# A change to a kernel

A Trainium2 kernel in Tile for eight cores. Each change is traced through the code before it is run; then its result is given, and at the end why.

## The inputs

From the reference program:

~~~python
D_MODEL = 1024
BATCH = 1
SEQ = 1024
DEPTH = 2
N_MIXERS = 2
N_A_LAYERS = (DEPTH + 1) // 2
N_B_LAYERS = DEPTH // 2
HGRN_EXPAND = 128
HGRN_HEADS = D_MODEL // HGRN_EXPAND
HGRN_HEAD_K = HGRN_EXPAND
HGRN_HEAD_V = D_MODEL // HGRN_HEADS
HGRN_CHUNK = 32
CONV_WIDTH = 31
D_FF = 4 * D_MODEL
DEEPNORM_ALPHA = (2.0 * DEPTH) ** 0.25
DEEPNORM_BETA = (8.0 * DEPTH) ** -0.25
LN_EPS = 1e-5
RMS_EPS = 1e-6
GATE_EPS = 1e-6
kernel_name = "hgrn2_conformer_interleaved_deepnorm"
_drawn_inputs = setup_float32
def setup_float32(seed: int = 0) -> dict:
    key = jax.random.key(0)
    ks = jax.random.split(key, 20)
    D, F, K = D_MODEL, D_FF, CONV_WIDTH
    beta = DEEPNORM_BETA
    def nrm(k, shape, scale):
        return jax.random.normal(k, shape, jnp.float32) * scale
    x = nrm(ks[0], (BATCH, SEQ, D), 1.0)
    ln_mix_g = 1.0 + nrm(ks[1], (DEPTH, D), 0.02)
    ln_mix_b = nrm(ks[2], (DEPTH, D), 0.02)
    ln_ffn_g = 1.0 + nrm(ks[3], (DEPTH, D), 0.02)
    ln_ffn_b = nrm(ks[4], (DEPTH, D), 0.02)
    ffn_w1 = nrm(ks[5], (DEPTH, D, F), D ** -0.5 * beta)
    ffn_w2 = nrm(ks[6], (DEPTH, F, D), F ** -0.5 * beta)
    col_scale = jnp.concatenate([jnp.ones((2 * D,), jnp.float32), jnp.full((D,), beta, jnp.float32),
                                 jnp.ones((D,), jnp.float32)])
    a_w_in = nrm(ks[7], (N_A_LAYERS, D, 4 * D), D ** -0.5) * col_scale
    a_lb_logits = nrm(ks[8], (N_A_LAYERS, D), 0.5)
    a_norm_g = 1.0 + nrm(ks[9], (N_A_LAYERS, D), 0.02)
    a_w_out = nrm(ks[10], (N_A_LAYERS, D, D), D ** -0.5 * beta)
    b_w_pw1 = nrm(ks[11], (N_B_LAYERS, D, 2 * D), D ** -0.5)
    b_b_pw1 = nrm(ks[12], (N_B_LAYERS, 2 * D), 0.02)
    b_w_dw = nrm(ks[13], (N_B_LAYERS, K, D), K ** -0.5)
    b_b_dw = nrm(ks[14], (N_B_LAYERS, D), 0.02)
    b_ln_g = 1.0 + nrm(ks[15], (N_B_LAYERS, D), 0.02)
    b_ln_b = nrm(ks[16], (N_B_LAYERS, D), 0.02)
    b_w_pw2 = nrm(ks[17], (N_B_LAYERS, D, D), D ** -0.5 * beta)
    b_b_pw2 = nrm(ks[18], (N_B_LAYERS, D), 0.02)
    return {"x": x, "ln_mix_g": ln_mix_g, "ln_mix_b": ln_mix_b, "ln_ffn_g": ln_ffn_g, "ln_ffn_b": ln_ffn_b,
            "ffn_w1": ffn_w1, "ffn_w2": ffn_w2,
            "a_w_in": a_w_in, "a_lb_logits": a_lb_logits, "a_norm_g": a_norm_g, "a_w_out": a_w_out,
            "b_w_pw1": b_w_pw1, "b_b_pw1": b_b_pw1, "b_w_dw": b_w_dw, "b_b_dw": b_b_dw,
            "b_ln_g": b_ln_g, "b_ln_b": b_ln_b, "b_w_pw2": b_w_pw2, "b_b_pw2": b_b_pw2}
def setup_float32(seed=0):
    import zlib
    import numpy as np
    out = dict(_drawn_inputs(seed))
    spreads = {}
    factors = {'a_norm_g': 8.0,
     'b_b_pw1': 8.0,
     'b_b_dw': 7.133,
     'b_ln_g': 8.0,
     'b_ln_b': 8.0,
     'b_b_pw2': 4.16}
    for name, (base, spread) in spreads.items():
        noise = np.random.default_rng([zlib.crc32(name.encode()), seed]).standard_normal(out[name].shape)
        drawn = base * np.exp(spread * noise) if base else spread * noise
        out[name] = __import__('jax').numpy.asarray(drawn.astype(out[name].dtype))
    for name, factor in factors.items():
        out[name] = (out[name] * factor).astype(out[name].dtype)
    return out
def setup_inputs():
    return {k: jnp.asarray(v).astype(jnp.bfloat16) for k, v in setup_float32(0).items()}
~~~

## The kernel

This version passes the check below.

~~~python
import math
import concourse.bass as bass
from concourse import mybir
from concourse.libnrt import ArmIdentity, get_dma_mask_from_physical
BF = mybir.dt.bfloat16
F32 = mybir.dt.float32
AF = mybir.ActivationFunctionType
ALU = mybir.AluOpType
ET = mybir.EngineType
RG = [list(range(8))]
P = 128
KD = 8
ALPHA = math.sqrt(2.0)
IA = 1.0 / ALPHA
SQA = ALPHA ** -0.5
LN_EPS = 1e-5
LN2 = math.log(2.0)
SH = 22.0 * LN2
def input_shard_spec():
    return {}
def kernel(tc, ins, outs):
    nc = tc.nc
    pid = nc.partition_id()
    with (
        tc.tile_pool(name="const", bufs=1) as cp,
        tc.tile_pool(name="ring", bufs=16) as ring,
        tc.tile_pool(name="keep", bufs=1) as kp,
        tc.tile_pool(name="ps", bufs=8, space=bass.MemoryType.PSUM) as pp,
    ):
        _body(tc, nc, pid, ins, outs, cp, ring, kp, pp)
def _rank_of(phys):
    return ArmIdentity(phys, n=512).logical % 8
def _body(tc, nc, pid, ins, outs, cp, ring, kp, pp):
    def bank(name):
        return pp.tile([P, 512], F32, name=name, tag="b")
    def bank_bf(name, n=8):
        return pp.tile([P, n, P], BF, name=name, tag="b")
    def mm(out, lhsT, rhs, start, stop):
        nc.tensor.matmul(out, lhsT, rhs, start=start, stop=stop)
    act = nc.scalar.activation
    V = nc.vector
    G = nc.gpsimd
    x = ins["x"]
    msch = tc.manual_schedule(engines={ET.PE, ET.Activation, ET.Pool, ET.DVE})
    msch.__enter__()
    hp = tc.tile_pool(name="mix", bufs=1)
    mp = hp.__enter__()
    zero_r = mp.tile([P, 512], BF, name="zero_r")
    G.memset(zero_r[:], 0.0)
    zero_l = cp.tile([P, P], BF, name="zero_l")
    G.memset(zero_l[:], 0.0)
    ident = cp.tile([P, P], BF, name="ident")
    G.memset(ident[:], 0.0)
    G.affine_select(out=ident[:], in_=ident[:], compare_op=ALU.not_equal, fill=1.0, base=0,
                    pattern=[[-1, P]], channel_multiplier=1)
    m8 = mp.tile([P, 64, 8], F32, name="m8")
    G.memset(m8[:], 1.0)
    G.memset(m8[:, :, 0:1], 0.0)
    m16 = mp.tile([P, 4, 16], F32, name="m16")
    G.memset(m16[:], 1.0)
    G.memset(m16[:, :, 0:1], 0.0)
    def cbias(val, name):
        t = cp.tile([P, 1], F32, name=name)
        G.memset(t[:], val)
        return t
    b_rms = cbias(1e-6, "b_rms")
    mhalf = cbias(-0.5, "mhalf")
    b_s = cbias(-SH, "b_s")
    mM = mp.tile([P, 4, 16, 8], BF, name="mM")
    G.memset(mM[:], 2.0 ** 44)
    G.affine_select(out=mM[:], in_=mM[:], compare_op=ALU.is_ge, fill=0.0, base=0,
                    pattern=[[0, 4], [-8, 16], [0, 8]], channel_multiplier=1)
    G.affine_select(out=mM[:], in_=mM[:], compare_op=ALU.is_ge, fill=0.0, base=0,
                    pattern=[[0, 4], [8, 16], [1, 8]], channel_multiplier=-1)
    m1 = mp.tile([P, 4, 8, 2, 8], BF, name="m1")
    G.memset(m1[:], 0.0)
    m1t = mp.tile([P, 4, 8, 8], BF, name="m1t")
    G.memset(m1t[:], 1.0)
    G.affine_select(out=m1t[:], in_=m1t[:], compare_op=ALU.is_ge, fill=0.0, base=0,
                    pattern=[[0, 4], [-16, 8], [0, 8]], channel_multiplier=1)
    G.affine_select(out=m1t[:], in_=m1t[:], compare_op=ALU.is_ge, fill=0.0, base=7,
                    pattern=[[0, 4], [16, 8], [0, 8]], channel_multiplier=-1)
    G.tensor_copy(m1[:, :, :, 1, :], m1t[:])
    meanw = mp.tile([P, P], BF, name="meanw")
    G.memset(meanw[:], 1.0 / 128.0)
    ones = cp.tile([P, P], BF, name="ones")
    G.memset(ones[:], 1.0)
    ones1 = ones[0:1, :]
    identA = cp.tile([P, P], BF, name="identA")
    G.tensor_scalar(identA[:], ident[:], ALPHA, None, op0=ALU.mult)
    id64 = cp.tile([P, 64], BF, name="id64")
    G.tensor_tensor(id64[:], ident[:, 0:64], ident[:, 64:128], op=ALU.add)
    w_in = ins["a_w_in"]
    def load_w(idx, name, eng):
        t = mp.tile([P, KD, P], BF, name=name)
        eng.dma_start(
            out=t[:],
            in_=w_in[0, :, bass.ds(pid * P + idx * 1024, P)].rearrange("(k p) f -> p k f", p=P),
        )
        return t
    xT = mp.tile([P, KD, 1024], BF, name="xT")
    xs = []
    for i in range(4):
        t = mp.tile([P, 1024], BF, name=f"xs{i}")
        nc.scalar.dma_start(out=t[:], in_=x[0, i * P:(i + 1) * P, :])
        xs.append(t)
    wq = load_w(0, "wq", nc.sync)
    wf = load_w(1, "wf", nc.sync)
    for k in range(KD):
        nc.sync.dma_start_transpose(out=xT[:, k, 512:1024], in_=x[0, 512:1024, k * P:(k + 1) * P])
        if k == 5:
            wv = load_w(2, "wv", nc.sync)
    wg = load_w(3, "wg", nc.sync)
    nc.scalar.preload_act_table_set("silu_and_others")
    stream, small, gate = [], [], []
    def wchunk(src, name):
        t = ring.tile([P, src.shape[0] // P, src.shape[1]], BF, name=name, tag="w")
        d = nc.sync.dma_start(out=t[:], in_=src.rearrange("(k p) f -> p k f", p=P))
        lag = 3
        if len(stream) >= lag:
            tc.add_manual_dep(d.ins, stream[-lag].ins.name,
                              mybir.DependencyInfo(mybir.DependencyClass.Sync, mybir.DependencyReason.DATA),
                              reason="few weight loads in flight")
        if len(stream) >= 14 and gate:
            tc.add_manual_dep(d.ins, gate.pop().ins.name,
                              mybir.DependencyInfo(mybir.DependencyClass.Sync, mybir.DependencyReason.DATA),
                              reason="the exchange goes first")
        stream.append(d)
        if small:
            small.pop(0)()
        return t
    def wblock(src, rows_, cols, name):
        return [wchunk(src[rows_ + 512 * i:rows_ + 512 * (i + 1), cols:cols + 512], f"{name}_{i}") for i in range(2)]
    vrows = cp.tile([P, P], BF, name="vrows")
    xo = cp.tile([P, 1024], BF, name="xo")
    wdn = cp.tile([31, 1024], BF, name="wdn")
    bdw = cp.tile([1, 1024], BF, name="bdw")
    bp2 = cp.tile([1, 1024], BF, name="bp2")
    def later(dst, src):
        small.append(lambda: nc.sync.dma_start(out=dst, in_=src))
    kp_rows = lambda name: ins[name].rearrange("l (k p) -> (l k) p", p=P)
    later(vrows[96:97, :], ins["a_norm_g"][:, bass.ds(pid * P, P)])
    for r0, n, name in ((0, 16, "ln_mix_g"), (16, 16, "ln_mix_b"), (32, 16, "ln_ffn_g"), (48, 16, "ln_ffn_b"),
                        (64, 16, "b_b_pw1"), (80, 8, "b_ln_g"), (88, 8, "b_ln_b")):
        later(vrows[r0:r0 + n, :], kp_rows(name))
    later(xo[:], x[0, bass.ds(pid * P, P), :])
    later(wdn[:], ins["b_w_dw"][0, :, :])
    later(bdw[:], ins["b_b_dw"][:, :])
    later(bp2[:], ins["b_b_pw2"][:, :])
    wo = [wblock(ins["a_w_out"][0], 0, n * 512, f"wo{n}") for n in range(2)]
    early = [wblock(ins["ffn_w1"][0], 0, ch * 512, f"w1_{ch}") for ch in range(4)]
    def warm(n, rhs=None):
        wb = bank("warm")
        for i in range(n):
            mm(wb[:], zero_l[:], rhs, True, True)
    def t_(name, shape=(P, 512), dt=BF, h=0):
        return mp.tile(list(shape), dt, name=f"{name}{h}")
    def f32t(name, h, shape=(P, 512)):
        return mp.tile(list(shape), F32, name=f"{name}{h}", tag="f32", bufs=9)
    def proj(pairs):
        pss = [bank(f"{n}{h}") for _, n, h in pairs]
        for k in range(KD):
            for (w, n, h), ps in zip(pairs, pss):
                mm(ps[:], w[:, k, :], xT[:, k, h * 512:(h + 1) * 512], k == 0, k == KD - 1)
        return pss
    def proj_v(h):
        vps = bank(f"vps{h}")
        for c in range(4):
            tok = (4 * h + c) * P
            for k in range(KD):
                mm(vps[:, c * P:(c + 1) * P], xT[:, k, tok:tok + P], wv[:, k, :], k == 0, k == KD - 1)
        return vps
    EA, EB, EMq, EMk, kk, Pm, Dc, lin_ = {}, {}, {}, {}, {}, {}, {}, {}
    sq, gs, Vb = {}, {}, {}
    ffs = {}
    us, lm, cc_, dM, dB, args, lin = {}, {}, {}, {}, {}, {}, {}
    flat = lambda ap: ap.rearrange("p a b -> p (a b)")
    def e_(h, fps):
        us[h] = f32t("e", h)
        act(us[h][:], fps[:], AF.Exp, scale=-1.0)
    def u_(h):
        u = f32t("u", h)
        V.tensor_scalar(u[:], us[h][:], 1.0, 1.0e6, op0=ALU.add, op1=ALU.min)
        us[h] = u
    def lm_(h):
        lm[h] = f32t("lm", h)
        act(lm[h][:], us[h][:], AF.Ln)
    def ff_(h):
        ffs[h] = f32t("ff", h)
        act(ffs[h][:], lm[h][:], AF.Exp, scale=-1.0)
    def kk_(h):
        kk[h] = t_("kk", h=h)
        V.tensor_scalar(kk[h][:], ffs[h][:], -1.0, 1.0, op0=ALU.mult, op1=ALU.add)
    def c_(h):
        c = cc_[h] = f32t("c", h, (P, 64, 8))
        V.tensor_tensor_scan(flat(c[:]), flat(m8[:]), lm[h][:], 0.0, ALU.mult, ALU.add)
    def dM_(h):
        c = cc_[h]
        dM[h] = f32t("dM", h, (P, 64, 8))
        V.tensor_tensor(dM[h][:], c[:], c[:, :, 3:4].broadcast_to([P, 64, 8]), op=ALU.subtract)
    def dB_(h):
        c = cc_[h]
        dB[h] = f32t("dB", h, (P, 64, 8))
        G.tensor_tensor(dB[h][:], c[:], c[:, :, 7:8].broadcast_to([P, 64, 8]), op=ALU.subtract)
    def lin_(h):
        lin[h] = mp.tile([P, 4, 16], F32, name=f"lin{h}")
        V.tensor_tensor_scan(flat(lin[h][:]), flat(m16[:]), cc_[h][:, :, 7], 0.0, ALU.mult, ALU.add)
    def args_(h):
        ar = args[h] = mp.tile([P, 5, 64], F32, name=f"args{h}")
        l64 = flat(lin[h][:])
        lex = ar[:, 3, :]
        G.tensor_tensor(lex, l64, cc_[h][:, :, 7], op=ALU.subtract)
        G.tensor_tensor(ar[:, 4, :].rearrange("p (a b) -> p a b", b=16),
                        lin[h][:, :, 15:16].broadcast_to([P, 4, 16]), lin[h][:], op=ALU.subtract)
        for li, g in enumerate((2, 4, 8)):
            a = ar[:, li, :].rearrange("p (n two g) -> p n two g", two=2, g=g)
            lx = lex.rearrange("p (n two g) -> p n two g", two=2, g=g)
            ln_ = l64.rearrange("p (n two g) -> p n two g", two=2, g=g)
            n = 64 // (2 * g)
            mid_ = lx[:, :, 1, 0:1].broadcast_to([P, n, g])
            G.tensor_tensor(a[:, :, 0, :], mid_, ln_[:, :, 0, :], op=ALU.subtract)
            G.tensor_tensor(a[:, :, 1, :], lx[:, :, 1, :], mid_, op=ALU.subtract)
    def EMk_(h):
        EMk[h] = t_("EMk", h=h)
        act(EMk[h][:], flat(dM[h][:]), AF.Exp, bias=b_s[:])
    def EMq_(h):
        EMq[h] = t_("EMq", h=h)
        act(EMq[h][:], flat(dM[h][:]), AF.Exp, scale=-1.0, bias=b_s[:])
    def EB_(h):
        EB[h] = t_("EB", h=h)
        act(EB[h][:], flat(dB[h][:]), AF.Exp)
    def EA_(h):
        EA[h] = t_("EA", h=h)
        act(EA[h][:], flat(cc_[h][:]), AF.Exp, scale=-1.0)
    def Pm_(h):
        Pm[h] = mp.tile([P, 5, 64], BF, name=f"Pm{h}")
        act(Pm[h][:], args[h][:], AF.Exp, scale=-1.0)
        Dc[h] = mp.tile([P, 4], F32, name=f"Dc{h}")
        act(Dc[h][:], lin[h][:, :, 15], AF.Exp, scale=-1.0)
    qA, qM, kB, kM, kE, qI, lev = {}, {}, {}, {}, {}, {}, {}
    v8 = lambda ap: ap.rearrange("p (a b) -> p a b", b=8)
    def level(h, s, li, eng):
        g = (2, 4, 8)[li]
        src = (kB, qA)[s][h]
        if (h, g) not in lev:
            lev[h, g] = t_(f"lev{g}_", h=h)
        n = 64 // (2 * g)
        r = lambda ap: ap.rearrange("p (n two g w) -> p n two g w", two=2, g=g, w=8)
        pr = Pm[h][:, li, :].rearrange("p (n two g) -> p n two g", two=2, g=g)
        eng.tensor_tensor(r(lev[h, g][:])[:, :, s], r(src[:])[:, :, s],
                          pr[:, :, s, :].unsqueeze(3).broadcast_to([P, n, g, 8]), op=ALU.mult)
    def mul(d, name, h, a, b):
        d[h] = t_(name, h=h)
        V.tensor_tensor(d[h][:], a[h][:], b[h][:], op=ALU.mult)
    def kE_(h):
        kE[h] = t_("kE", h=h)
        V.tensor_tensor(v8(kE[h][:]), v8(kB[h][:]), Pm[h][:, 4, :].unsqueeze(2).broadcast_to([P, 64, 8]), op=ALU.mult)
    def qI_(h):
        qI[h] = t_("qI", h=h)
        G.tensor_tensor(v8(qI[h][:]), v8(qA[h][:]), Pm[h][:, 3, :].unsqueeze(2).broadcast_to([P, 64, 8]), op=ALU.mult)
    kET, sA, sB, sC, ops_ = {}, {}, {}, {}, {}
    send = kp.tile([P, 8, P], BF, name="send")
    st_ = [None]
    pM_, p1_, po_, kv_ = {}, {}, {}, {}
    kps_, p1s, mps_, Sb_ = {}, {}, {}, {}
    def kps(h):
        kps_[h] = bank_bf(f"kps{h}", 4)
        for c in range(4):
            nc.tensor.transpose(kps_[h][:, c, :], kE[h][:, c * P:(c + 1) * P], ident[:])
    def kET_(h):
        kET[h] = t_("kET", (P, 4, P), h=h)
        nc.scalar.copy(kET[h][:], kps_[h][:])
    def diag(h):
        for d, name, a, b in ((pM_, "pM", kM, qM), (p1_, "p1", kB, qA)):
            d[h] = bank(f"{name}{h}")
            for c in range(4):
                cs = slice(c * P, (c + 1) * P)
                mm(d[h][:, cs], a[h][:, cs], b[h][:, cs], True, True)
    def sAB_(h):
        sA[h] = t_("sA", h=h)
        V.tensor_tensor(sA[h][:], pM_[h][:], mM[:].rearrange("p a b c -> p (a b c)"), op=ALU.mult)
        sB[h] = t_("sB", h=h)
        V.tensor_tensor(sB[h][:], p1_[h][:], m1[:].rearrange("p a b c d -> p (a b c d)"), op=ALU.mult)
    def levmm(h):
        po = po_[h] = bank(f"po{h}")
        mm(po[:], zero_l[:], zero_r[:], True, False)
        for g in (8, 4, 2):
            w = 8 * g
            for c in range(4):
                for j in range(P // (2 * w)):
                    b = c * P + j * 2 * w
                    mm(po[2 * w * j:2 * w * j + w, b + w:b + 2 * w], lev[h, g][:, b:b + w],
                       lev[h, g][:, b + w:b + 2 * w], False, False)
        mm(po[:], zero_l[:], zero_r[:], False, True)
    def sC_(h):
        sC[h] = t_("sC", h=h)
        nc.scalar.copy(sC[h][:], po_[h][:])
    def kv(h):
        kv_[h] = bank(f"kv{h}")
        for c in range(4):
            cs = slice(c * P, (c + 1) * P)
            mm(kv_[h][:, cs], kET[h][:, c, :], Vb[h][:, cs], True, True)
    def state(h):
        S = st_[0]
        Sb = Sb_[h] = {}
        for c in range(4):
            cs = slice(c * P, (c + 1) * P)
            if S is not None:
                Sb[c] = mp.tile([P, P], BF, name=f"Sb{h}{c}")
                G.tensor_copy(Sb[c][:], S[:])
            Sn = mp.tile([P, P], F32, name=f"S{h}{c}")
            if S is None:
                V.tensor_copy(Sn[:], kv_[h][:, cs])
            elif not (h == 1 and c == 3):
                V.scalar_tensor_tensor(Sn[:], S[:], Dc[h][:, c:c + 1], kv_[h][:, cs], op0=ALU.mult, op1=ALU.add)
            S = Sn
        st_[0] = S
    def out(h):
        Sb = Sb_[h]
        ops = ops_[h] = bank(f"ops{h}")
        for c in range(4):
            cs = slice(c * P, (c + 1) * P)
            mm(ops[:, cs], Vb[h][:, cs], sA[h][:, cs], True, False)
            mm(ops[:, cs], Vb[h][:, cs], sB[h][:, cs], False, False)
            mm(ops[:, cs], Vb[h][:, cs], sC[h][:, cs], False, c not in Sb)
            if c in Sb:
                mm(ops[:, cs], Sb[c][:], qI[h][:, cs], False, True)
    osq, t1, rr = {}, {}, {}
    def osq_(h):
        osq[h] = t_("osq", h=h)
        act(osq[h][:], ops_[h][:], AF.Square)
    def mean(h):
        mps_[h] = bank(f"mps{h}")
        mm(mps_[h][:], meanw[:], osq[h][:], True, True)
    def t1_(h):
        t1[h] = t_("t1", h=h)
        V.scalar_tensor_tensor(t1[h][:], ops_[h][:], ngh[:], gs[h][:], op0=ALU.mult, op1=ALU.mult)
    def rr_(h):
        rl = f32t("rl", h)
        act(rl[:], mps_[h][:], AF.Ln, bias=b_rms[:])
        rr[h] = t_("rr", h=h)
        act(rr[h][:], rl[:], AF.Exp, scale=-0.5)
    def send_(h):
        d = V.tensor_tensor(send[:, 4 * h:4 * h + 4, :].rearrange("p a b -> p (a b)"), t1[h][:], rr[h][:], op=ALU.mult)
        if h == 1:
            gate.append(d)
    def silu(name, ps, h, dst):
        dst[h] = t_(name, h=h)
        act(dst[h][:], ps[:], AF.Silu)
    def cpV(h, vps):
        Vb[h] = t_("V", h=h)
        nc.scalar.copy(Vb[h][:], vps[:])
    def cpV(h, vps):
        Vb[h] = t_("V", h=h)
        nc.scalar.copy(Vb[h][:], vps[:])
    recv = kp.tile([P, 8, P], BF, name="recv")
    warm(8, zero_r[:])
    for i in range(4):
        pt = bank_bf(f"pt{i}")
        for k in range(KD):
            nc.tensor.transpose(pt[:, k, :], xs[i][:, k * P:(k + 1) * P], ident[:])
        V.tensor_copy(xT[:, :, i * P:(i + 1) * P], pt[:])
    (q0,) = proj([(wq, "q", 0)])
    silu("sq", q0, 0, sq)
    nc.scalar.preload_act_table_set("natural_log_exp_and_others")
    (f0,) = proj([(wf, "f", 0)])
    e_(0, f0)
    u_(0)
    lm_(0)
    c_(0)
    ff_(0)
    dM_(0)
    (f1,) = proj([(wf, "f", 1)])
    e_(1, f1)
    u_(1)
    lm_(1)
    dB_(0)
    lin_(0)
    kk_(0)
    args_(0)
    (q1,) = proj([(wq, "q", 1)])
    v0 = proj_v(0)
    (g0,) = proj([(wg, "g", 0)])
    EMk_(0)
    EMq_(0)
    c_(1)
    EA_(0)
    dM_(1)
    lin_(1)
    dB_(1)
    EB_(0)
    Pm_(0)
    mul(kM, "kM", 0, kk, EMk)
    mul(qM, "qM", 0, sq, EMq)
    mul(kB, "kB", 0, kk, EB)
    mul(qA, "qA", 0, sq, EA)
    cpV(0, v0)
    ff_(1)
    level(0, 0, 0, G)
    level(0, 0, 1, G)
    kE_(0)
    level(0, 1, 0, G)
    level(0, 1, 1, V)
    level(0, 0, 2, V)
    level(0, 1, 2, V)
    args_(1)
    kps(0)
    diag(0)
    EMk_(1)
    EB_(1)
    kET_(0)
    kk_(1)
    EMq_(1)
    EA_(1)
    sAB_(0)
    mul(kM, "kM", 1, kk, EMk)
    mul(kB, "kB", 1, kk, EB)
    qI_(0)
    levmm(0)
    Pm_(1)
    sC_(0)
    kv(0)
    cctx = tc.collective(replica_groups=RG, shared_outs=[recv[:]], sems=1)
    cc = cctx.__enter__()
    state(0)
    (g1,) = proj([(wg, "g", 1)])
    nc.scalar.preload_act_table_set("silu_and_others")
    silu("sq", q1, 1, sq)
    silu("gs", g0, 0, gs)
    silu("gs", g1, 1, gs)
    nc.scalar.preload_act_table_set("natural_log_exp_and_others")
    level(1, 0, 0, G)
    level(1, 0, 1, G)
    kE_(1)
    level(1, 0, 2, V)
    mul(qM, "qM", 1, sq, EMq)
    mul(qA, "qA", 1, sq, EA)
    level(1, 1, 0, G)
    level(1, 1, 1, V)
    level(1, 1, 2, V)
    qI_(1)
    out(0)
    v1 = proj_v(1)
    osq_(0)
    cpV(1, v1)
    kps(1)
    kET_(1)
    diag(1)
    mean(0)
    vps_ = bank_bf("vecps")
    nc.tensor.transpose(vps_[:, 0, 0:97], vrows[0:97, :], ident[0:97, 0:97])
    vec = cp.tile([P, 97], F32, name="vec")
    V.tensor_copy(vec[:], vps_[:, 0, 0:97])
    ngh = cp.tile([P, 1], F32, name="ngh")
    V.tensor_scalar(ngh[:], vec[:, 96:97], IA, None, op0=ALU.mult)
    rr_(0)
    t1_(0)
    sAB_(1)
    levmm(1)
    kv(1)
    sC_(1)
    state(1)
    send_(0)
    out(1)
    osq_(1)
    mean(1)
    t1_(1)
    rr_(1)
    send_(1)
    inc = cc.remote_dma_broadcast_einops(recv[:], send[:], remote_sem=cc.sems[0], rearrange="R P S F -> S P R F")
    cc.wait_inc(cc.sems[0], inc, acquire=[recv[:]])
    cctx.__exit__(None, None, None)
    wb = bank("warm")
    for i in range(10):
        mm(wb[:], zero_l[:], zero_r[:], True, True)
    hp.__exit__(None, None, None)
    msch.__exit__(None, None, None)
    with tc.tile_pool(name="tok", bufs=1) as tp, tc.tile_pool(name="tok2", bufs=2) as tp2, \
            tc.manual_schedule(engines={ET.PE, ET.Activation, ET.Pool, ET.DVE}):
        KORD = (0, 2, 1, 3, 4, 5, 6, 7)
        negones = tp.tile([P, P], BF, name="negones")
        G.memset(negones[:], -1.0)
        eps1 = (LN_EPS, cbias(LN_EPS, "eps1"))
        eps2 = (LN_EPS / 2, cbias(LN_EPS / 2, "eps2"))
        zero_t = tp.tile([P, 512], BF, name="zero_t")
        G.memset(zero_t[:], 0.0)
        def ln_stats(ys, eps, pool, copies):
            st = tp2.tile([P, len(ys), 6], F32, name="st", tag="st")
            yb = {}
            mv = tp2.tile([P, 2], F32, name="mv")
            rstd = tp2.tile([P, 1], F32, name="rstd")
            def copy(ps, lo, hi):
                t = tp2.tile([P, hi - lo], BF, name=f"yb{lo}", tag=f"yb{lo}")
                nc.scalar.copy(t[:], ps[:])
                for k in range(lo // P, hi // P):
                    yb[k] = t[:, k * P - lo:(k + 1) * P - lo]
            for n, y in enumerate(ys):
                V.bn_stats(st[:, n, :], y[0][:])
                if copies:
                    copy(*y)
            V.bn_aggr(mv[:], st[:].rearrange("p a b -> p (a b)"))
            if pool:
                ve = tp2.tile([P, 1], F32, name="ve")
                V.tensor_scalar(ve[:], mv[:, 1:2], eps[0], None, op0=ALU.add)
                G.tensor_tensor(rstd[:], ve[:], mhalf[:], op=ALU.pow)
            else:
                lv = tp2.tile([P, 1], F32, name="lv")
                act(lv[:], mv[:, 1:2], AF.Ln, bias=eps[1][:])
                act(rstd[:], lv[:], AF.Exp, scale=-0.5)
            return mv, rstd, yb
        def ln_apply(ys, eps, evac, pool=False):
            mv, rstd, yb = ln_stats(ys, eps, pool, True)
            warm(5, zero_t[:])
            d1 = tp2.tile([P, P], BF, name="d1")
            V.tensor_scalar(d1[:], ident[:], rstd[:], None, op0=ALU.mult)
            d2 = tp2.tile([P, P], BF, name="d2")
            V.tensor_scalar(d2[:], ident[:], rstd[:], mv[:, 0:1], op0=ALU.mult, op1=ALU.mult)
            pts = []
            for q in range(4):
                pt = pp.tile([P, 2, P], F32, name=f"lnT{q}", tag="b")
                for j in range(2):
                    mm(pt[:, j, :], yb[2 * q + j], d1[:], j == 0, False)
                mm(pt[:], negones[:], d2[:].unsqueeze(1).broadcast_to([P, 2, P]), False, True)
                pts.append(pt)
            for k in KORD:
                evac(k, pts[k // 2][:, k % 2, :])
        def ln_full(ys, eps, goff, boff, name):
            pairs = [tp2.tile([P, 2, P], BF, name=f"xt{k}", tag=f"xt{k}") for k in range(4)]
            tiles = [pairs[k // 2][:, k % 2, :] for k in range(KD)]
            def evac(k, ps):
                g_, b_ = vec[:, goff + k:goff + k + 1], vec[:, boff + k:boff + k + 1]
                if k in (2, 3, 6):
                    act(tiles[k], ps, AF.Identity, scale=g_, bias=b_)
                else:
                    V.tensor_scalar(tiles[k], ps, g_, b_, op0=ALU.mult, op1=ALU.add)
            ln_apply(ys, eps, evac)
            xpairs[name] = pairs
            return lambda k: tiles[k]
        xpairs = {}
        YSPLIT = ((0, 512), (512, 896), (896, 1024))
        def out_proj(lhs, wc, extra, order=None):
            def term(ps, i, lo, hi, last):
                n = lo // 512
                mm(ps[:], lhs(i), wc[n][i // 4][:, i % 4, lo - 512 * n:hi - 512 * n], False, last)
            ys = []
            for lo, hi in YSPLIT:
                ps = pp.tile([P, hi - lo], F32, name=f"y{lo}", tag="b")
                ys.append((ps, lo, hi))
            idx = list(order if order is not None else range(4 * len(wc[0])))
            for grp in ([ys[:2], ys[2:]] if order is not None else [[y] for y in ys]):
                for ps, lo, hi in grp:
                    extra(ps, lo, hi)
                for i in idx:
                    for ps, lo, hi in grp:
                        term(ps, i, lo, hi, i == idx[-1])
            return ys
        def resid(xt, idn):
            def f(ps, lo, hi):
                for j in range((hi - lo) // P):
                    mm(ps[:, j * P:(j + 1) * P], xt(lo // P + j), idn[:], j == 0, False)
            return f
        def up_proj(pss, w, xt, first):
            if first:
                (ps,) = pss
                for k in KORD:
                    for j in range(4):
                        mm(ps[:, j * P:(j + 1) * P], w[k // 4][:, k % 4, j * P:(j + 1) * P], xt(k),
                           k == KORD[0] and j == 0, k == KORD[-1] and j == 3)
                return
            for j in range(4):
                ps, o = pss[j * len(pss) // 4], (j % (4 // len(pss))) * P
                for k in range(KD):
                    mm(ps[:, o:o + P], w[k // 4][:, k % 4, j * P:(j + 1) * P], xt(k), k == 0, k == KD - 1)
        def ffn(layer, xt):
            w1, w2 = ins["ffn_w1"], ins["ffn_w2"]
            hT = []
            for ch in range(8):
                w = early.pop(0) if early else wblock(w1[layer], 0, ch * 512, f"w1_{ch}")
                ps = bank(f"h{ch}")
                up_proj([ps], w, xt, ch == 0)
                r = tp2.tile([P, 512], BF, name="relu")
                act(r[:], ps[:], AF.Relu, scale=SQA)
                hh = tp.tile([P, 512], BF, name=f"hT{ch}", tag=f"hT{ch}")
                V.tensor_tensor(hh[:], r[:], r[:], op=ALU.mult)
                hT.append(hh)
            wc = [sum([wblock(w2[layer], q * 1024, n * 512, f"w2_{n}{q}") for q in range(4)], []) for n in range(2)]
            return out_proj(lambda i: hT[i // 4][:, (i % 4) * P:(i % 4 + 1) * P], wc, resid(xt, ident))
        ys = out_proj(lambda i: recv[:, i, :], wo,
                      lambda ps, lo, hi: mm(ps[:], ident[:], xo[:, lo:hi], True, False))
        x1 = ln_full(ys, eps2, 0, 16, "x1")
        wps_ = bank_bf("wdps")
        for k in range(KD):
            nc.tensor.transpose(wps_[:, k, 0:31], wdn[:, k * P:(k + 1) * P], ident[0:31, 0:31])
        wd = cp.tile([P, KD, 32], BF, name="wd")
        G.memset(wd[:], 0.0)
        V.tensor_copy(wd[:, :, 0:31], wps_[:, :, 0:31])
        dg = []
        for s in range(2):
            o = slice(64 * s, 64 * s + 64)
            w2t = cp.tile([P, KD, 16], BF, name=f"wd{s}")
            for tp_ in range(2):
                d = slice(64 * (s ^ tp_), 64 * (s ^ tp_) + 64)
                V.tensor_copy(w2t[d], wd[o, :, tp_::2])
            dgs = tp.tile([P, KD, 16, 64], BF, name=f"dg{s}")
            dg.append([])
            for t in range(KD):
                d = dgs[:, t]
                eng = V if t in (1, 4, 6) else G
                eng.tensor_tensor(d, w2t[:, t, :].unsqueeze(2).broadcast_to([P, 16, 64]),
                                  id64[:].unsqueeze(1).broadcast_to([P, 16, 64]), op=ALU.mult)
                dg[s].append(d)
        ue, hb, uu = [], [], {}
        for half in range(2):
            for s in range(2):
                uu[half, s] = tp.tile([P, 4, 158], BF, name=f"uu{half}{s}")
                G.memset(uu[half, s][:, :, 157:158], 0.0)
            ue.append(tp.tile([P, 4, P], BF, name=f"ue{half}"))
            t = tp.tile([P, 9, 4, 30], BF, name=f"hb{half}")
            G.memset(t[:, 0], 0.0)
            hb.append(t)
        evs = [tp.tile([P, 8, w], BF, name=f"ev{n}") for n, w in enumerate((256, 256, 512))]
        for ev in evs:
            G.memset(ev[:], 0.0)
        cctx = tc.collective(replica_groups=RG, shared_outs=[hb[0][:], hb[1][:]], sems=2)
        cc = cctx.__enter__()
        ys = ffn(0, x1)
        x2 = ln_full(ys, eps2, 32, 48, "x2")
        nc.scalar.preload_act_table_set("sigmoid_and_others")
        w1p = ins["b_w_pw1"]
        for half in range(2):
            wgt = wblock(w1p[0], 0, 1024 + half * 512, f"wgt{half}")
            pg = bank(f"pg{half}")
            up_proj([pg], wgt, x2, half == 0)
            wa = wblock(w1p[0], 0, half * 512, f"wa{half}")
            pa = [pp.tile([P, 256], F32, name=f"pa{half}{i}", tag="b") for i in range(2)]
            up_proj(pa, wa, x2, False)
            sgs = []
            for j in range(4):
                t = half * 4 + j
                sg = tp2.tile([P, P], BF, name=f"sg{j}")
                act(sg[:], pg[:, j * P:(j + 1) * P], AF.Sigmoid, bias=vec[:, 72 + t:73 + t])
                sgs.append(sg)
            for j in range(4):
                t = half * 4 + j
                V.scalar_tensor_tensor(ue[half][:, j, :], pa[j // 2][:, (j % 2) * P:(j % 2 + 1) * P],
                                       vec[:, 64 + t:65 + t], sgs[j][:], op0=ALU.add, op1=ALU.mult)
            hs = tp.tile([P, 4, 30], BF, name=f"hs{half}")
            V.tensor_copy(hs[:], ue[half][:, :, 98:128])
            for s in range(2):
                o = slice(64 * s, 64 * s + 64)
                d = slice(64 - 64 * s, 128 - 64 * s)
                V.tensor_copy(uu[half, s][o, :, 30:158], ue[half][o])
                V.tensor_copy(uu[half, s][d, :, 29:157], ue[half][o])
            inc = cc.remote_dma_broadcast_einops(hb[half][:, 1:9], hs[:], remote_sem=cc.sems[half],
                                                 repeat="R P a F -> S P R a F")
            cc.wait_inc(cc.sems[half], inc, acquire=[hb[half][:]])
            if True:
                halo = hb[half][:, bass.ds(pid, 1), :, :].rearrange("p o a f -> p (o a) f")
                for s in range(2):
                    o = slice(64 * s, 64 * s + 64)
                    d = slice(64 - 64 * s, 128 - 64 * s)
                    V.tensor_copy(uu[half, s][o, :, 0:30], halo[o])
                    V.tensor_copy(uu[half, s][d, :, 0:29], halo[o, :, 1:30])
        cctx.__exit__(None, None, None)
        nc.scalar.preload_act_table_set("silu_and_others")
        cps = []
        for half in range(2):
            ps = bank(f"conv{half}")
            mm(ps[:], ones1, bdw[:, half * 512:(half + 1) * 512], True, False)
            for j in range(4):
                for s in range(2):
                    for i in range(16):
                        mm(ps[:, j * P + 64 * s:j * P + 64 * s + 64], uu[half, s][:, j, 2 * i:2 * i + P],
                           dg[s][4 * half + j][:, i, :], False, j == 3 and s == 1 and i == 15)
            cps.append(ps)
        cctx = tc.collective(replica_groups=RG, shared_outs=[e[:] for e in evs], sems=3)
        cc = cctx.__enter__()
        sT = [tp.tile([P, P], BF, name=f"sT{k}") for k in range(KD)]
        def evac_s(k, ps):
            act(sT[k][:], ps, AF.Silu, scale=vec[:, 80 + k:81 + k], bias=vec[:, 88 + k:89 + k])
        ln_apply([(cps[0], 0, 512), (cps[1], 512, 1024)], eps1, evac_s, pool=True)
        nc.scalar.preload_act_table_set("natural_log_exp_and_others")
        w2p = ins["b_w_pw2"]
        wp2 = [wblock(w2p[0], 0, n * 512, f"wp2{n}") for n in range(2)]
        def extra(ps, lo, hi):
            resid(x2, identA)(ps, lo, hi)
            mm(ps[:], ones1, bp2[:, lo:hi], False, False)
        ys = out_proj(lambda i: sT[i][:], wp2, extra, order=KORD)
        x3 = ln_full(ys, eps1, 8, 24, "x3")
        gB = tp.tile([P, 1024], BF, name="gB")
        nc.sync.dma_start(out=gB[:], in_=ins["ln_ffn_g"][1, :].partition_broadcast(P))
        bB = tp.tile([P, 1024], BF, name="bB")
        nc.sync.dma_start(out=bB[:], in_=ins["ln_ffn_b"][1, :].partition_broadcast(P))
        ys = ffn(1, x3)
        mv, rstd, _ = ln_stats(ys, eps2, False, False)
        nmr = tp2.tile([P, 1], F32, name="nmr")
        V.scalar_tensor_tensor(nmr[:], mv[:, 0:1], -1.0, rstd[:], op0=ALU.mult, op1=ALU.mult)
        out = outs[0]
        OSPLIT = ((0, 256), (256, 512), (512, 1024))
        o2s = [tp.tile([P, hi - lo], BF, name=f"o2{lo}") for lo, hi in OSPLIT]
        for y, (lo, hi) in ((0, (0, 256)), (0, (256, 512)), (1, (512, 896)), (2, (896, 1024))):
            w, src = hi - lo, ys[y][0][:, lo - YSPLIT[y][0]:hi - YSPLIT[y][0]]
            n = min(lo // 256, 2)
            dst = o2s[n][:, lo - OSPLIT[n][0]:hi - OSPLIT[n][0]]
            o1 = tp2.tile([P, w], F32, name=f"o1{lo}")
            act(o1[:], src, AF.Identity, scale=rstd[:], bias=nmr[:])
            og = tp2.tile([P, w], BF, name=f"og{lo}")
            V.tensor_tensor(og[:], o1[:], gB[:, lo:hi], op=ALU.mult)
            V.tensor_tensor(dst, og[:], bB[:, lo:hi], op=ALU.add)
        def home(arm):
            phys = int(arm) % 128
            chip = phys - phys % 8
            peers = {q: _rank_of(q) for q in range(chip, chip + 8)}
            root = next(q for q in peers if peers[q] == 0)
            masks = {q: get_dma_mask_from_physical(q, root) for q in peers}
            return peers[phys], root, masks[phys], sum(bin(m).count("1") for m in masks.values())
        for n, (lo, hi) in enumerate(OSPLIT):
            for arm in tc.SwitchCoreId([ET.Pool], n=512):
                rank, root, mask, total = home(arm)
                for i in (range(3) if n == 0 else ()):
                    cc.remote_dma(evs[i][:, rank, :], o2s[i][:], remote_sem=cc.sems[i], pid=root % 8,
                                  routing_id=arm.pa.rid, dma_engine_mask=mask)
                if rank == 0:
                    cc.wait_inc(cc.sems[n], total, acquire=[evs[n][:]])
            nc.scalar.dma_start(out=out[0, :, lo:hi].rearrange("(r p) c -> p r c", p=P), in_=evs[n][:])
        cctx.__exit__(None, None, None)
~~~

## The check

Each version is built for the chip and then run in the instruction-level simulator with its race detector on. The run must end, and the outputs must be finite and agree with the reference within bounds. A version can fail by a data race, a semaphore race, a deadlock, NaN or inf, wrong values, a read of memory that it has not written, or a refusal by the build. The simulator fills memory that was never written with NaN and refuses most reads of bytes that still belong to an earlier tile. Tile gives a tile its slot at its first write; tiles of one tag take their slots in the order in which the code first writes them, while other ready work may be reordered; a deadlock over slots is found when the kernel is built.

## Change 1, to the kernel above

~~~diff
--- before.py
+++ after.py
@@ -136,6 +136,7 @@
     wdn = cp.tile([31, 1024], BF, name="wdn")
     bdw = cp.tile([1, 1024], BF, name="bdw")
     bp2 = cp.tile([1, 1024], BF, name="bp2")
+    gbr = cp.tile([1, 2048], BF, name="gbr")
     def later(dst, src):
         small.append(lambda: nc.sync.dma_start(out=dst, in_=src))
     kp_rows = lambda name: ins[name].rearrange("l (k p) -> (l k) p", p=P)
@@ -147,12 +148,15 @@
     later(wdn[:], ins["b_w_dw"][0, :, :])
     later(bdw[:], ins["b_b_dw"][:, :])
     later(bp2[:], ins["b_b_pw2"][:, :])
+    later(gbr[:, 0:1024], ins["ln_ffn_g"][1:2, :])
+    later(gbr[:, 1024:2048], ins["ln_ffn_b"][1:2, :])
     wo = [wblock(ins["a_w_out"][0], 0, n * 512, f"wo{n}") for n in range(2)]
     early = [wblock(ins["ffn_w1"][0], 0, ch * 512, f"w1_{ch}") for ch in range(4)]
     def warm(n, rhs=None):
         wb = bank("warm")
         for i in range(n):
             mm(wb[:], zero_l[:], rhs, True, True)
+        return wb
     def t_(name, shape=(P, 512), dt=BF, h=0):
         return mp.tile(list(shape), dt, name=f"{name}{h}")
     def f32t(name, h, shape=(P, 512)):
@@ -477,6 +481,7 @@
     msch.__exit__(None, None, None)
     with tc.tile_pool(name="tok", bufs=1) as tp, tc.tile_pool(name="tok2", bufs=2) as tp2, \
             tc.manual_schedule(engines={ET.PE, ET.Activation, ET.Pool, ET.DVE}):
+        gB, bcast = tp.tile([P, 2048], BF, name="gB"), []
         KORD = (0, 2, 1, 3, 4, 5, 6, 7)
         negones = tp.tile([P, P], BF, name="negones")
         G.memset(negones[:], -1.0)
@@ -510,7 +515,9 @@
             return mv, rstd, yb
         def ln_apply(ys, eps, evac, pool=False):
             mv, rstd, yb = ln_stats(ys, eps, pool, True)
-            warm(5, zero_t[:])
+            wb = warm(4, zero_t[:])
+            q = len(bcast)
+            mm(wb[:], ones1, gbr[:, q * 512:(q + 1) * 512], True, True)
             d1 = tp2.tile([P, P], BF, name="d1")
             V.tensor_scalar(d1[:], ident[:], rstd[:], None, op0=ALU.mult)
             d2 = tp2.tile([P, P], BF, name="d2")
@@ -524,6 +531,8 @@
                 pts.append(pt)
             for k in KORD:
                 evac(k, pts[k // 2][:, k % 2, :])
+            bcast.append(gB[:, q * 512:(q + 1) * 512])
+            nc.scalar.copy(bcast[-1], wb[:])
         def ln_full(ys, eps, goff, boff, name):
             pairs = [tp2.tile([P, 2, P], BF, name=f"xt{k}", tag=f"xt{k}") for k in range(4)]
             tiles = [pairs[k // 2][:, k % 2, :] for k in range(KD)]
@@ -687,10 +696,6 @@
             mm(ps[:], ones1, bp2[:, lo:hi], False, False)
         ys = out_proj(lambda i: sT[i][:], wp2, extra, order=KORD)
         x3 = ln_full(ys, eps1, 8, 24, "x3")
-        gB = tp.tile([P, 1024], BF, name="gB")
-        nc.sync.dma_start(out=gB[:], in_=ins["ln_ffn_g"][1, :].partition_broadcast(P))
-        bB = tp.tile([P, 1024], BF, name="bB")
-        nc.sync.dma_start(out=bB[:], in_=ins["ln_ffn_b"][1, :].partition_broadcast(P))
         ys = ffn(1, x3)
         mv, rstd, _ = ln_stats(ys, eps2, False, False)
         nmr = tp2.tile([P, 1], F32, name="nmr")
@@ -706,7 +711,7 @@
             act(o1[:], src, AF.Identity, scale=rstd[:], bias=nmr[:])
             og = tp2.tile([P, w], BF, name=f"og{lo}")
             V.tensor_tensor(og[:], o1[:], gB[:, lo:hi], op=ALU.mult)
-            V.tensor_tensor(dst, og[:], bB[:, lo:hi], op=ALU.add)
+            V.tensor_tensor(dst, og[:], gB[:, 1024 + lo:1024 + hi], op=ALU.add)
         def home(arm):
             phys = int(arm) % 128
             chip = phys - phys % 8
~~~

### Trace

1. The diff, hunk by hunk.
 - `gbr = cp.tile([1, 2048], BF)`: a new SBUF row of 4096 bytes in the pool `const`.
 - Two more `later(...)` entries, filling the columns 0:1024 and 1024:2048 of `gbr`, are appended to the list `small`.
 - `warm` now returns its bank `wb` (tag `b`).
 - `gB` becomes [P, 2048] in `tp`, made early, with a list `bcast`.
 - `ln_apply`: five warming matmuls become four, plus one matmul of `ones1` by a 512-column slice of `gbr` into `wb`.
 - The end of `ln_apply`: the slice of `gB` is appended to `bcast`, and ScalarE copies `wb` into it.
 - The two broadcast DMAs and the tile `bB` go.
 - The final add reads `gB[:, 1024 + lo:1024 + hi]`.

2. Space. `gbr` adds 4 KiB per partition. `gB` of 4096 bytes replaces `gB` and `bB` of 2048 each, so `tp` does not grow. During the mixing phase the ring is 16 x 4 KiB = 64 KiB, `const` about 15 KiB with `gbr`, `keep` 4 KiB and `mix` roughly 113 KiB: near 196 KiB of the 208 KiB usable. The later phase is lower, near 185 KiB. There is room.

3. The new matmul's operands. `ones1 = ones[0:1, :]` is a stationary operand of one partition and 128 columns; `gbr[:, q*512:(q+1)*512]` is a moving operand of one partition and 512 columns, both starting at partition 0. The output is [128, 512] fp32, exactly one 2 KiB bank. `start=True` clears the bits of the whole bank and overwrites, so the zeros from the four warming matmuls do not matter, and each row of `wb` becomes the bf16 row exactly. Legal, and numerically exact.

4. Indices of `bcast`. `ln_apply` is called for x1 (q = 0), x2 (q = 1), the silu norm (q = 2) and x3 (q = 3), then `ln_stats` alone serves the last norm. q = 0 and 1 cover gB[0:1024] from `ln_ffn_g[1]`, q = 2 and 3 cover gB[1024:2048] from `ln_ffn_b[1]`. The final multiply reads lo..hi below 1024 and the add 1024 + lo, up to 2048. These match.

5. Does holding `wb` until the end of `ln_apply` exhaust the eight banks? At x1 the tiles of tag `b` are three `y` banks, `wb` and four `lnT` banks: 8. The `y` banks are released by `bn_stats` and the copies, which precede `d1`. The next first write of tag `b` after x1 is `wdps`, needing the oldest released, a `y` bank. In the silu norm two conv banks, `wb` and four `lnT` make 7. No cycle over slots appears.

6. Engine and order of the copy. ScalarE reads a PSUM bank and writes bf16 to SBUF; both are allowed. The copy follows the `evac` calls on ScalarE's queue, and Tile orders it after the matmul into `wb`. The bank is not shared with another live tile, so there is no collision.

7. Removed lines. The two broadcast DMAs and the waits that Tile attached to them go with `bB`. The readers of `gB` now depend on the four ScalarE copies. `bB` has no reader left. That part is complete.

8. Who writes `gbr` before the first read? `later` only appends a lambda: `small.append(lambda: nc.sync.dma_start(out=dst, in_=src))`. A lambda runs only in `wchunk`: `if small: small.pop(0)()`, one per call. The count of entries in order: `a_norm_g` is 1, the loop over seven names makes 8, `xo` 9, `wdn` 10, `bdw` 11, `bp2` 12, the first half of `gbr` 13, the second 14.

9. The count of `wchunk` calls. `wblock` makes two chunks. `wo` is two blocks: 4 calls, popping entries 1 to 4. `early` is four blocks: 8 calls, popping entries 5 to 12. After `early` the list still holds two entries, both for `gbr`. The passing version had exactly 12 entries and 12 calls, so it drained there.

10. Is there another `wchunk` call before the first `ln_apply`? Between `early` and `x1 = ln_full(...)` the code runs the mixer, the exchange and `out_proj` over `recv` and the already made `wo`. `load_w` is a separate helper that does not pop. `out_proj` only indexes `wc`. So none.

11. The first reader and the first writer. `x1 = ln_full(ys, eps2, 0, 16, "x1")` issues `mm(wb[:], ones1, gbr[:, 0:512], True, True)` with q = 0. Then `ffn(0, x1)` takes `early.pop(0)` for ch 0 to 3, and at ch = 4 `early` is empty, so `wblock` is called: its first chunk issues the DMA into gbr[0:1024], its second the one into gbr[1024:2048]. The write is traced after the read.

12. Could scheduling put the DMA ahead of the read? Dependencies follow the order of the code, so the later write of the same bytes is a write after a read and has to wait for the matmul; it cannot feed it. The tile `gbr` also gets its slot at its first write, which has not happened at the x1 matmul. The read is thus of a tile without contents, on every schedule. If the run went on, the unwritten bytes would be NaN and would reach gB[0:512] and the output; that would come after the read itself.

13. The later reads: x2 is normalised after ch = 4 of `ffn(0)`, so q = 1, 2 and 3 read columns that the two DMAs have written, with Tile's wait. Only q = 0 is affected.

14. Weighing. Banks, operands, indices and space close. The one fault is certain and comes first: the q = 0 matmul reads `gbr[:, 0:512]` before any write, because 14 queued loads meet only 12 chunk calls before x1. The forecast is a failure by a read of memory never written, with NaN in the output as its consequence if the read were let through.

Verdict before the run: it reads memory that it has not written, or goes out of bounds (chance of passing: 3 in 100).

### Result

The version read memory that it had not written, or went out of bounds.

~~~text
concourse.bass_interp.WorkerFailure: Worker process crashed during simulation: 1 (exit code 1), 2 (exit code 1), 3 (exit code 1), 4 (exit code 1), 5 (exit code 1), 6 (exit code 1), 7 (exit code 1), 8 (exit code 1)
Worker 1 raised RuntimeError: Attempt to read data for sbuf tensor gbr_189 (id: 35) accessed memory that's uninitialized
(The other workers' errors are in this exception's `raised`, and on stderr.)
~~~

## Trying a fix

Steps 8 to 11 found it. The tensor `gbr_189` in the message is their `gbr`, read at q = 0 while entries 13 and 14 of `small` still wait for a chunk call. Draining `small` right after `early` traces both loads before `x1`.

~~~diff
--- before.py
+++ after.py
@@ -153,4 +153,6 @@
     wo = [wblock(ins["a_w_out"][0], 0, n * 512, f"wo{n}") for n in range(2)]
     early = [wblock(ins["ffn_w1"][0], 0, ch * 512, f"w1_{ch}") for ch in range(4)]
+    while small:
+        small.pop(0)()
     def warm(n, rhs=None):
         wb = bank("warm")
~~~

Both loads now precede the first matmul on `gbr`, so Tile makes that matmul wait for its half. The two loads depend on no later work, `stream` still counts 12 chunks, and no tile is added. The remaining risk is a fault hidden behind the read, in the eight banks or the copies into `gB`: at `x1` the `y` banks are freed first. That risk looks small. Chance of passing: 93 in 100.

The patched version read memory that it had not written, or went out of bounds.

~~~text
concourse.bass_interp.WorkerFailure: Worker process crashed during simulation: 1 (exit code 1), 2 (exit code 1), 3 (exit code 1), 4 (exit code 1), 5 (exit code 1), 6 (exit code 1), 7 (exit code 1), 8 (exit code 1)
Worker 1 raised RuntimeError: Attempt to read data for sbuf tensor gB_768 (id: 138) accessed memory that's potentially conflicting with
- zero_r_118 (line 48, id: 6)
(The other workers' errors are in this exception's `raised`, and on stderr.)
~~~

### A second try, on top of the first

The first cause was right and its fault is gone: `gbr` is no longer named, and the run reaches a second fault that it hid. Now a read of `gB_768` meets bytes that still belong to `zero_r_118`, id 6, allocated at line 48. In `ln_apply` the added `q = len(bcast)` is overwritten by the older `for q in range(4):`, which leaves q = 3. So all four calls append `gB[:, 1536:2048]` and copy there. `gB[:, 0:1536]` is never written, and the final multiply reads `gB[:, lo:hi]` from column 0. Step 4 took the count as surviving the loop. The destination has to be fixed before the loop, beside the matmul that uses the same q. Appending it there does that, and `bcast[-1]` still names it at the copy.

~~~diff
--- before.py
+++ after.py
@@ -520,4 +520,5 @@
             wb = warm(4, zero_t[:])
             q = len(bcast)
+            bcast.append(gB[:, q * 512:(q + 1) * 512])
             mm(wb[:], ones1, gbr[:, q * 512:(q + 1) * 512], True, True)
             d1 = tp2.tile([P, P], BF, name="d1")
@@ -534,5 +535,4 @@
             for k in KORD:
                 evac(k, pts[k // 2][:, k % 2, :])
-            bcast.append(gB[:, q * 512:(q + 1) * 512])
             nc.scalar.copy(bcast[-1], wb[:])
         def ln_full(ys, eps, goff, boff, name):
~~~

The slices 0:512, 512:1024, 1024:1536 and 1536:2048 are now each written once, from the matching slice of `gbr`, before the final multiply and add. Taking a slice writes nothing, so the first write of `gB` is still the copy at the end of `x1`, which waits for the last use of `zero_r`. Tiles, banks and queue order stay the same. What remains is a difference in values, and the rows pass through unchanged, so the risk is small. Chance of passing: 94 in 100.

The patched version passed the check.

The run confirms the two repairs together; the patched version was not run on a chip. The drain alone had already removed the `gbr` message in the first try, while the hunk that appends earlier was tested only with it. The patch cures both faults and keeps the whole change. It gives up spreading the last two loads over chunk calls. Renaming the variable of `for q in range(4):` would also mend the second fault.

## Why change 1 failed

The rule of the first fault is the check's own: no read of memory never written. A load queued as a lambda is no write until the lambda runs, and before the change the list held exactly as many entries as there were chunk calls before `x1`.

The rule of the second is Python's: a `for` loop rebinds its name in the enclosing function. Before the change nothing in `ln_apply` used q after that loop, and `gB` was filled by its own DMA.

On a chip (not run) the stale `gbr` result would land in columns that later copies overwrite, but gB[0:1536] would never be written, so by the code the version's output would be wrong there too.

The trace in hindsight. The forecast was right. Steps 8 to 11 decided it for `gbr`. The first version stopped there; the first try's run then exposed the fault in `gB`, and that try's forecast, which called a hidden fault a small risk, missed it.

Step 4, "These match", is false: q is 3 after `for q in range(4):`, so all four copies write gB[1536:2048]. Step 7, "The readers of `gB` now depend on the four ScalarE copies" and "That part is complete", is false: gB[0:1536] has no writer. Step 12, "would reach gB[0:512] and the output", is false: it would reach gB[1536:2048], overwritten by later calls. Step 14, "The one fault" and "indices ... close", is false: there are two faults. Its "with NaN in the output as its consequence" is false as well: the NaN of the q = 0 read would be overwritten, and what would spoil the output is the unwritten gB[0:1536]. The patched version has neither fault.

To carry over. When a change queues extra loads on a list drained by other calls, count the entries and the calls before the first reader. When a helper uses a name across its body, look for an inner loop that rebinds it.
